# A change to a kernel

A Trainium2 kernel in raw Bass. Each change is traced through the code before it is run; then its result is given, and at the end why.

## The inputs

From the reference program:

~~~python
D_MODEL = 1024
BATCH = 1
SEQ = 256
DEPTH = 1
DEC_BATCH = 1
DEC_SEQ = 1024
PAST_LEN = 512
GRID_W = 64
D_CONV = 512
CONV_WIDTH = 31
N_HEADS_NA = 8
HEAD_DIM = 64
D_ATTN = N_HEADS_NA * HEAD_DIM
NA_ROWS_MAX = 8
NA_COLS = 16
N_EXPERTS = 16
D_EXPERT = 2048
EC_CAPACITY = 2
N_MOD = 6
EPS = 1e-6
D_IN = 2 * D_CONV + 3 * D_ATTN + 2 * D_MODEL
kernel_name = "hybrid_conformer_natten_ec_diffusion_step"
_drawn_inputs = setup_inputs
def setup_inputs(seed: int = 0) -> dict:
    key = jax.random.key(seed)
    ks = jax.random.split(key, 24)
    def nrm(k, shape, scale):
        return jax.random.normal(k, shape, jnp.float32) * scale
    L = DEPTH
    return {
        'x_prompt': nrm(ks[0], (BATCH, SEQ, D_MODEL), 1.0),
        'x_sample': nrm(ks[1], (DEC_BATCH, DEC_SEQ, D_MODEL), 1.0),
        'cache_ctx_k': nrm(ks[2], (DEC_BATCH, L, PAST_LEN, N_HEADS_NA, HEAD_DIM), 1.0),
        'cache_ctx_v': nrm(ks[3], (DEC_BATCH, L, PAST_LEN, N_HEADS_NA, HEAD_DIM), 1.0),
        'c': nrm(ks[4], (DEC_BATCH, D_MODEL), 1.0),
        'c_ctx': nrm(ks[5], (D_MODEL,), 1.0),
        'w_ada': nrm(ks[6], (L, D_MODEL, N_MOD * D_MODEL), 0.5 * D_MODEL ** -0.5),
        'b_ada': nrm(ks[7], (L, N_MOD * D_MODEL), 0.02),
        'norm1_g': 1.0 + nrm(ks[8], (L, D_MODEL), 0.02),
        'w_in': nrm(ks[9], (L, D_MODEL, D_IN), D_MODEL ** -0.5),
        'conv_dw_w': nrm(ks[10], (L, CONV_WIDTH, D_CONV), CONV_WIDTH ** -0.5),
        'conv_dw_b': nrm(ks[11], (L, D_CONV), 0.02),
        'conv_ln_g': 1.0 + nrm(ks[12], (L, D_CONV), 0.02),
        'conv_ln_b': nrm(ks[13], (L, D_CONV), 0.02),
        'w_conv_pw': nrm(ks[14], (L, D_CONV, D_MODEL), D_CONV ** -0.5),
        'na_rpb': nrm(ks[15], (L, N_HEADS_NA, 2 * NA_ROWS_MAX - 1, 2 * NA_COLS - 1), 0.1),
        'w_attn_o': nrm(ks[16], (L, D_ATTN, D_MODEL), D_ATTN ** -0.5),
        'w_out': nrm(ks[17], (L, D_MODEL, D_MODEL), D_MODEL ** -0.5),
        'norm2_g': 1.0 + nrm(ks[18], (L, D_MODEL), 0.02),
        'w_router': nrm(ks[19], (L, D_MODEL, N_EXPERTS), D_MODEL ** -0.5),
        'w_gate_e': nrm(ks[20], (L, N_EXPERTS, D_MODEL, D_EXPERT), D_MODEL ** -0.5),
        'w_up_e': nrm(ks[21], (L, N_EXPERTS, D_MODEL, D_EXPERT), D_MODEL ** -0.5),
        'w_down_e': nrm(ks[22], (L, N_EXPERTS, D_EXPERT, D_MODEL), D_EXPERT ** -0.5),
        'final_g': 1.0 + nrm(ks[23], (D_MODEL,), 0.02),
    }
def setup_inputs(seed=0):
    import zlib
    import numpy as np
    out = dict(_drawn_inputs(seed))
    spreads = {}
    factors = {'cache_ctx_k': 6.553,
     'cache_ctx_v': 5.582,
     'norm1_g': 3.104,
     'conv_dw_b': 8.0,
     'conv_ln_g': 8.0,
     'conv_ln_b': 8.0,
     'na_rpb': 174.183,
     'norm2_g': 7.209,
     'final_g': 23.729}
    for name, (base, spread) in spreads.items():
        noise = np.random.default_rng([zlib.crc32(name.encode()), seed]).standard_normal(out[name].shape)
        drawn = base * np.exp(spread * noise) if base else spread * noise
        out[name] = __import__('jax').numpy.asarray(drawn.astype(out[name].dtype))
    for name, factor in factors.items():
        out[name] = (out[name] * factor).astype(out[name].dtype)
    return out
~~~

## The kernel

This version passes the check below. Parts that the changes do not touch are left out, as marked.

~~~python
from contextlib import ExitStack
import numpy as np
import concourse.bass as bass
from concourse import mybir
ALU = mybir.AluOpType
ACT = mybir.ActivationFunctionType
F32 = mybir.dt.float32
U32 = mybir.dt.uint32
AX_X = mybir.AxisListType.X
ds = bass.ds
P = 128
D = 1024
KD = D // P
TS, TP = 1024, 256
T = TS + TP
NT = T // P
GRID_W = 64
ROWS = TS // GRID_W
PAST = 512
DC = 512
KC = DC // P
TAPS = 31
PAD = TAPS // 2
DH = 64
HEADS = 8
NE = 16
DE = 2048
KE = DE // P
CAP_S, CAP_P = 2 * TS // NE, 2 * TP // NE
CAP = CAP_S + CAP_P
EPS = 1e-6
MASKED = -1e30
RPB_R, RPB_C = 15, 31
SLOTS = 14
TOK = [(0, 512), (512, 512), (1024, 256)]
GLU_W = TS + TP + 4 * PAD
GLU_AT = [PAD, PAD + 512, TS + 3 * PAD]
CONV_W = GLU_W - 2 * PAD
CONV_AT = [0, 512, TS + 2 * PAD]
PAIRS = []
# ... lines 41 to 44 left out
def window_masks():
    q = np.arange(P) % GRID_W
    start = np.clip(q - 8, 0, GRID_W - 16)[:, None]
    kc = np.arange(GRID_W)[None, :]
    col = np.where((kc >= start) & (kc < start + 16), 0.0, MASKED).astype(np.float32)
    m = np.repeat(col[:, None, :], 10, axis=1)
    m[GRID_W:, 1, :] = MASKED
    m[:GRID_W, 9, :] = MASKED
    return np.ascontiguousarray(m)
def backbone(nc, A, O):
    ctx = ExitStack()
    with ctx:
        def sem(name):
            return ctx.enter_context(nc.semaphore(name))
        arena = ctx.enter_context(nc.sbuf_tensor("arena", [P, 53120], F32))
        def at(off, *dims):
            n = int(np.prod(dims))
            v = arena[:, off:off + n]
            if len(dims) == 1:
                return v
            names = "abcd"[:len(dims)]
            return v.rearrange(f"p ({' '.join(names)}) -> p {' '.join(names)}",
                               **{k: d for k, d in zip(names, dims)})
        bank = [ctx.enter_context(nc.psum_tensor(f"bank{i}", [P, 512], F32)) for i in range(8)]
        HT, CONV, GLU = 0, 10240, 15480
        Q, K, V = 21400, 26520, 31640
        R = 36760
        hT = at(HT, KD, T)
        conv = at(CONV, KC, CONV_W)
        glu = at(GLU, KC, GLU_W)
        qT = at(Q, KC, T)
# ... lines 76 to 86 left out
        S = at(R + 4096, 2, 576)
        Pr = at(R + 5248, 2, 1088)
        PT = at(R + 7424, 2, 1152)
        qz = at(R + 9728, 4, P)
        kraw = at(R + 4096, PAST // P, DC)
        kst = at(R + 6144, 2, DC)
        merged = at(K, KD, T)
        wm = [at(R + 3072 * i, 24, P) for i in range(2)]
        gs = at(R + 6144, 2, 2, 512)
        mt = at(R + 8192, 2, 2, 512)
        wo = at(HT, KD, D)
        x1 = at(R, NT, D)
        g1row = at(20480, 2, D)
        mt6 = at(22528, 2, 512)
        h2T = at(K, KD, T)
        slot = [at(4096 * i, 16, 256) for i in range(6)]
# ... lines 103 to 112 left out
        C = R + 10240
        def const(*dims):
            nonlocal C
            v = at(C, *dims)
            C += int(np.prod(dims))
            return v
# ... lines 119 to 128 left out
        marks = const(16)
# ... lines 130 to 136 left out
        GP = 2 * 32 + NE
        vals, valsR, idxu = const(P), const(P), const(P)
        idxf, idxfR = const(P), const(P)
        half_off = const(1)
        rows, dwr = at(C, P), at(C + P, DC)
        modrow = at(C + P + DC, 2, 256)
        braw = at(C, 2, SLOTS, GRID_W)
        mask = at(C + 2 * SLOTS * GRID_W, 10, GRID_W)
        diag = at(C, 2, P)
        affT = const(T)
        work = at(C, TS // 2)
        aff80 = at(C + TS // 2, 4, GP)
        affT_scr = affT[:, 0:D]
        lgT = affT[0:NE, :]
        C += T
        assert C <= 53120, C
        CV = dict(c=0, ctx=8, n1=16, n2=24, bada=32, dwb=80, lng=84, lnb=88)
        sh1, sc1, g1c, sh2, sc2, g2c = (mod[:, 8 * i:8 * i + 8, :] for i in range(6))
        xhat = nc.dram_tensor("xhat", (T, D), F32, kind="Internal").ap()
        yacc = nc.dram_tensor("yacc", (T, D), F32, kind="Internal").ap()
        RP = 64
        NR = HEADS * RPB_R * RPB_C
        rpbp = nc.dram_tensor("rpbp", (RP + NR + RP,), F32, kind="Internal")
# ... lines 160 to 172 left out
        wm_in = [sem(f"wm_in{i}") for i in range(2)]
# ... lines 174 to 189 left out
        ln_sum, ln_mid, ln_sq, ln_var, ln_std, ln_norm, ln_done = (
            sem(n) for n in ("ln_sum", "ln_mid", "ln_sq", "ln_var", "ln_std", "ln_norm", "ln_done"))
        bias_ok, qz_ok = sem("bias_ok"), sem("qz_ok")
        s_ready, s_added, nmax_ok, p_ok = sem("s_ready"), sem("s_added"), sem("nmax_ok"), sem("p_ok")
        tg_ready, tg_act, tg_dve, o_ready, o_done = sem("tg_ready"), sem("tg_act"), sem("tg_dve"), sem("o_ready"), sem("o_done")
        m_ready, m_sig, m_done = sem("m_ready"), sem("m_sig"), sem("m_done")
        g1_diag, g1_ps, g1_ok = sem("g1_diag"), sem("g1_ps"), sem("g1_ok")
        o6_ready, o6_done, x1_ok, sq6, std6, xs6 = (sem(n) for n in ("o6_ready", "o6_done", "x1_ok", "sq6", "std6", "xs6"))
        x_in6 = sem("x_in6")
        t6_ready, t6_act, t6_dve = sem("t6_ready"), sem("t6_act"), sem("t6_dve")
        lg_ready, ex_in, ex_ok, aff_ok, aT_ready, aT_ok, topk_ok, kt_ready, kt_ok = (
            sem(n) for n in ("lg_ready", "ex_in", "ex_ok", "aff_ok", "aT_ready", "aT_ok", "topk_ok", "kt_ready", "kt_ok"))
        xhat_out, state_out, y_out = sem("xhat_out"), sem("state_out"), sem("y_out")
# ... lines 203 to 210 left out
        m_free, vv_ready, e_loc, s_part, sum_ok, rinv_ok = (sem(n) for n in ("m_free", "vv_ready", "e_loc", "s_part", "sum_ok", "rinv_ok"))
        rinv6, router, q_ok = sem("rinv6"), sem("router"), sem("q_ok")
        UNITS = []
# ... lines 214 to 217 left out
        NU = len(UNITS)
        LOCAL_UNITS = 2 * len(PAIRS)
        def blocks(u):
            qt, tok, nr, _, _ = UNITS[u]
            if nr == 0:
                return [[(b * P, P, ("v", tok // P + b)) for b in range(TP // P)]]
            g = [[(b * P, P, ("v", tok // P + b)) for b in range(4)],
                 [(576 + b * P, P, ("c", b)) for b in range(4)]]
            if nr == 9:
                g.append([(512, GRID_W, ("v", tok // P + 4))])
            return g
        GROUPS = []
        def order():
            out = [("S", 0)]
            for u in range(NU):
                if u + 1 < NU:
                    out.append(("S", u + 1))
                if u >= 1:
                    out.append(("V", u - 1))
                out.append(("T", u))
                if u >= 3 and u % 2:
                    out.append(("O", (u - 3) // 2))
            out += [("V", NU - 1), ("O", NU // 2 - 1)]
            return out
        ORDER = order()
# ... lines 243 to 247 left out
        NG = len(GROUPS)
        assert NG % 3 == 0, NG
        BY_DVE = [k == "P" and g == 0 for k, _, g in GROUPS]
        NG_DVE, NG_ACT = sum(BY_DVE), NG - sum(BY_DVE)
        def group_done_at(eng, hh, par, i):
            n = sum(x == BY_DVE[i] for x in BY_DVE[:i + 1])
            if BY_DVE[i]:
                eng.wait_ge(tg_dve, hh * (2 * NG_DVE) + (par * NG_DVE + n))
            else:
                eng.wait_ge(tg_act, hh * (2 * NG_ACT) + (par * NG_ACT + n))
        def groups_before(eng, hh, par):
            eng.wait_ge(tg_dve, hh * (2 * NG_DVE) + par * NG_DVE)
            eng.wait_ge(tg_act, hh * (2 * NG_ACT) + par * NG_ACT)
        block = ctx.enter_context(nc.Block())
        def tile_groups():
            return [(c, tc) for tc in range(3) for c in range(KD)]
        @block.sync
        def _(sp):
            def vec(name, row):
                n = int(np.prod(A[name].shape)) // P
                flat = A[name]
                while len(flat.shape) > 1:
                    flat = flat[0]
                sp.dma_start(rows[row:row + n, :], flat.rearrange("(k p) -> k p", p=P)).then_inc(rows_in, 16)
# ... lines 272 to 275 left out
            def ws_load(s, src, n0, n1):
                sp.dma_start(ws[s][:, :, 0:P], src[:, :, ds(n0, P)]).then_inc(ws_in[s], 16)
                sp.dma_start(ws[s][:, :, P:2 * P], src[:, :, ds(n1, P)]).then_inc(ws_in[s], 16)
# ... lines 279 to 308 left out
            def load_bias(hp):
                for h in range(2):
                    for half in range(2):
                        off = RP + (1 - half) * RPB_C + 15 - (GRID_W - 1)
                        src = bass.AP(rpbp, off + (2 * hp + h) * RPB_R * RPB_C,
                                      [[1, GRID_W], [RPB_C, SLOTS], [1, GRID_W]])
                        sp.dma_start(braw[64 * half:64 * half + 64, h, :, :], src).then_inc(bias_in, 16)
            sp.wait_ge(rpb_done, 48)
            sp.wait_ge(ada_copied, 26)
# ... lines 318 to 328 left out
            sp.wait_ge(o_done, 4 * NU // 2)
            sp.wait_ge(tg_act, 4 * NG_ACT)
            sp.wait_ge(tg_dve, 4 * NG_DVE)
            sp.wait_ge(state_out, 32)
            def wm_load(s, n0):
                for k0, nk, src in ((0, 8, w_in[:, :, ds(n0 + 2560, P)]), (8, 8, w_in[:, :, ds(n0 + 3584, P)]),
                                    (16, 4, w_pw[:, :, ds(n0, P)]), (20, 4, w_ao[:, :, ds(n0, P)])):
                    sp.dma_start(wm[s][:, k0:k0 + nk, :], src).then_inc(wm_in[s], 16)
            sp.wait_ge(vv_ready, 4 * NU)
            wm_load(0, 0)
            wm_load(1, P)
            with sp.Fori(0, 3) as i:
                for s in range(2):
                    sp.wait_ge(m_ready, i * 6 + 3 * (s + 1))
                    wm_load(s, i * 256 + (256 + P * s))
            sp.wait_ge(m_ready, 24)
            sp.dma_start(wo, w_out).then_inc(wo_in, 16)
            sp.wait_ge(m_done, 24)
            sp.dma_start(x1[:, 0:8, :], A["x_sample"][0].rearrange("(t p) d -> p t d", p=P)).then_inc(x_in6, 16)
            sp.dma_start(x1[:, 8:10, :], A["x_prompt"][0].rearrange("(t p) d -> p t d", p=P)).then_inc(x_in6, 16)
            def expert_load(e, c):
                s = (c + 2) % 6
                if c < 8:
                    sp.dma_start(slot[s][:, 0:8, :], w_g[e, :, :, 256 * c:256 * c + 256]).then_inc(slot_in[s], 16)
                    sp.dma_start(slot[s][:, 8:16, :], w_u[e, :, :, 256 * c:256 * c + 256]).then_inc(slot_in[s], 16)
                else:
                    n = 256 * (c - 8)
                    sp.dma_start(slot[s][:, 8:16, :], w_d[e, :, 8:16, n:n + 256]).then_inc(slot_in[s], 16)
                    sp.dma_start(slot[s][:, 0:8, :], w_d[e, :, 0:8, n:n + 256]).then_inc(slot_in[s], 16)
            for c in range(3):
                expert_load(0, c)
            def x1_store(t):
                sp.wait_ge(x1_ok, 2 * t + 2)
                sp.dma_start(yacc[P * t:P * t + P, :], x1[:, t, :]).then_inc(x1_out[t // 4], 16)
            def xhat_store(t):
                sp.wait_ge(xs6, t + 1)
                sp.dma_start(xhat[P * t:P * t + P, :], x1[:, t, :]).then_inc(xhat_out, 16)
# ... lines 366 to 378 left out
            def second_half(e):
                for c in range(6, 12):
                    sp.wait_ge(gu_ready, e * 16 + 2 * (c - 5))
                    expert_load(e, c)
# ... lines 383 to 443 left out
            def gather(e):
                pool.wait_ge(gidx_ok, e + 1)
                if not isinstance(e, int):
                    pool.wait_ge(tin_ready, e * 16)
                pool.sem_inc(pool_turn, 1)
                for i, cap in enumerate((CAP_S, CAP_P)):
                    nc.gpsimd.indirect_dma_start(
                        out=xg[0:cap, i, :], out_offset=None, in_=xhat,
                        in_offset=bass.IndirectOffsetOnAxis(ap=gidx[0:cap, i:i + 1].bitcast(U32), axis=0)).then_inc(gathered, 16)
# ... lines 453 to 466 left out
        def _(pe):
            def mm(out, lhsT, rhs, start, stop):
                return nc.tensor.matmul(out, lhsT, rhs, start=start, stop=stop)
            def tr(out, in_, n):
                return nc.tensor.transpose(out, in_, ident[0:n, 0:n])
# ... lines 472 to 479 left out
            def ada(s, b):
                for k in range(KD):
                    last = mm(bank[b][0:2, 0:256], cs[:, k, :], ws[s][:, k, :], k == 0, k == KD - 1)
                last.then_inc(ada_ready, 1)
            def ada_turn(b, n):
                pe.wait_ge(ada_row, n)
                for half in range(2):
                    last = mm(bank[b][:, 256 + 2 * half:258 + 2 * half], modrow[0:2, b - 6, P * half:P * half + P],
                              ident[0:2, 0:2], True, True)
                last.then_inc(ada_cols, 1)
            def turn(src, tc, scaled, ready, act_done, dve_done, b0):
                t0, n = TOK[tc]
                for g, (c, _) in list(enumerate(tile_groups()))[KD * tc:KD * tc + KD]:
                    if c == 0:
                        pe.wait_ge(scaled, (t0 + n) // P)
                    if g >= 4:
                        pe.wait_ge(dve_done if g % 2 else act_done, (g - 4) // 2 + 1)
                    for t in range(n // P):
                        last = tr(bank[b0 + g % 4][:, P * t:P * t + P], src[:, t0 // P + t, P * c:P * c + P], P)
                    last.then_inc(ready, 1)
# ... lines 500 to 569 left out
            SL, SC, TB, OB = (0, 1), (2, 3), (4, 5, 6), 7
            def head_pair(t, tile_of, hp):
                return t[:, ds(hp, 1), tile_of].rearrange("p a n -> p (a n)")
            with pe.Fori(0, 2) as hh:
                for par in range(2):
# ... lines 575 to 578 left out
                    for kind, u in ORDER:
                        qt, tok, nr, _, hd = UNITS[min(u, NU - 1)]
                        if kind == "S":
# ... lines 582 to 584 left out
                            if nr:
                                if u >= 1:
                                    pe.wait_ge(s_added, sl_ + u)
                                w = nr * GRID_W // 2
                                for b in range(2):
# ... lines 590 to 623 left out
                            group_done_at(pe, hh, par, gcount - 3)
                            tr(bank[TB[gcount % 3]][:, 0:P], otok[:, u % 2, :], P).then_inc(tg_ready, 1)
                            gcount += 1
                groups_before(pe, hh, 2)
            pe.wait_ge(tg_act, 4 * NG_ACT)
            pe.wait_ge(tg_dve, 4 * NG_DVE)
            with pe.Fori(0, 4) as i:
                for s in range(2):
                    pe.wait_ge(wm_in[s], i * 64 + 64)
                    for tc, (t0, n) in enumerate(TOK):
                        b = 4 * ((3 * s + tc) % 2)
                        pe.wait_ge(m_free, i * 6 + (3 * s + tc + 1))
                        for which, k0, nk, src, c0 in ((0, 0, 8, hT, t0), (1, 8, 8, hT, t0), (2, 16, 4, conv, CONV_AT[tc]), (3, 20, 4, qT, t0)):
                            for k in range(nk):
                                last = mm(bank[b + which][:, 0:n], wm[s][:, k0 + k, :], src[:, k, c0:c0 + n], k == 0, k == nk - 1)
                        last.then_inc(m_ready, 1)
            for cnd in range(2):
                for c in range(KD):
                    n = cnd * KD + c
                    pe.wait_ge(g1_diag, n + 1)
                    if c == 0:
                        pe.wait_ge(m_done, 24)
                    last = mm(bank[4 + 2 * cnd + c // 4][:, P * (c % 4):P * (c % 4) + P], ones, diag[:, n % 2, :], True, True)
                    last.then_inc(g1_ps, 1)
            pe.wait_ge(wo_in, 16)
            def out_tile(t):
                for h in range(2):
                    n = 2 * t + h
                    if n >= 4:
                        pe.wait_ge(o6_done, n - 3)
                    for k in range(KD):
                        last = mm(bank[n % 4][:, :], merged[:, k, P * t:P * t + P], wo[:, k, 512 * h:512 * h + 512], k == 0, k == KD - 1)
                    last.then_inc(o6_ready, 1)
            def router_logits(tc):
                t0, n = TOK[tc]
                pe.wait_ge(t6_act, 4 * (tc + 1))
                pe.wait_ge(t6_dve, 4 * (tc + 1))
                pe.wait_ge(o6_done, 17 + tc)
                for k in range(KD):
                    last = mm(bank[tc][0:NE, 0:n], wr[:, k, :], h2T[:, k, t0:t0 + n], k == 0, k == KD - 1)
                last.then_inc(lgT_ready, 1)
# ... lines 665 to 688 left out
            last.then_inc(kt_ready, 1)
            def gathered_in(e, before):
                pe.wait_ge(gathered, 32 * e + 32)
                if before is not None:
                    pe.wait_ge(hid_ok, before * 16 + 16)
                for c in range(KD):
                    tr(bank[4 + c // 4][:, P * (c % 4):P * (c % 4) + P], xg[:, 0, P * c:P * c + P], P).then_inc(tin_ready, 1)
                for c in range(KD):
                    tr(bank[6][:, CAP_P * c:CAP_P * c + CAP_P], xg[0:CAP_P, 1, P * c:P * c + P], CAP_P).then_inc(tin_ready, 1)
# ... lines 698 to 734 left out
        def _(act):
            A_ = nc.scalar.activation
# ... lines 737 to 739 left out
            def ada_row_copy(b, n):
                act.wait_ge(ada_ready, n)
                A_(modrow[0:2, b - 6, :], bank[b][0:2, 0:256], ACT.Copy).then_inc(ada_row, 1)
            def ada_copy(b, n, tile0):
                act.wait_ge(ada_cols, n)
                A_(modraw[:, ds(tile0, 2), :], bank[b][:, 256:260].rearrange("p (a c) -> p a c", c=2), ACT.Copy).then_inc(ada_copied, 1)
# ... lines 746 to 760 left out
            def ada_steps(tc, n, tile0):
                if tc:
                    ada_copy(5 + tc, n + tc, tile0 + 2 * (tc - 1))
                if tc < 2:
                    ada_row_copy(6 + tc, n + (tc + 1))
            def leave(dst, tc_, Ac, Bc, ready, done):
                for g, (c, tc) in enumerate(tile_groups()):
                    if g % 2 == 0 and tc == tc_:
                        t0, n = TOK[tc]
                        cnd = 1 if tc == 2 else 0
                        act.wait_ge(ready, g + 1)
                        A_(dst[:, c, t0:t0 + n], bank[4 + g % 4][:, 0:n], ACT.Identity, bias=Bc[:, c, cnd:cnd + 1],
                           scale=Ac[:, c, cnd:cnd + 1]).then_inc(done, 1)
# ... lines 774 to 801 left out
            def squares(tc):
                t0, n = TOK[tc]
                c0 = CONV_AT[tc]
                act.wait_ge(ln_mid, 4 * (tc + 1))
                A_(sq[tc % 2][:, :, 0:n], conv[:, :, c0:c0 + n], ACT.Square).then_inc(ln_sq, 1)
            def deviation(tc):
                t0, n = TOK[tc]
                act.wait_ge(ln_var, tc + 1)
                A_(rs[:, t0:t0 + n], bank[2 * tc + 1][:, 0:n], ACT.Sqrt, bias=eps, scale=1.0 / DC).then_inc(ln_std, 1)
            def cached_keys(h):
                act.wait_ge(kc_ready, h + 1)
                A_(kcT[:, h, :], bank[6 + h % 2][:, :], ACT.Copy).then_inc(kc_done, 1)
            squares(0)
            for t in range(2):
                act.wait_ge(ks_ready, t + 1)
                A_(kst[:, t, :], bank[6 + t][:, :], ACT.Copy).then_inc(ks_done, 1)
            squares(1)
            cached_keys(0)
# ... lines 820 to 834 left out
            SC, TB = (2, 3), (4, 5, 6)
# ... lines 836 to 843 left out
            with act.Fori(0, 2) as hh:
                for par in range(2):
                    hp = hh * 2 + par
                    su = hh * (2 * NU) + par * NU
                    for kind, n in plan:
                        if kind == "E":
# ... lines 850 to 857 left out
                            if nr:
                                act.wait_ge(s_added, hh * (2 * LOCAL_UNITS) + (par * LOCAL_UNITS + u + 1))
                                A_(Pr[:, u % 2, 0:nr * GRID_W], S[:, u % 2, 0:nr * GRID_W], ACT.Exp, bias=nmx[:, u % 2:u % 2 + 1],
                                   accum_out=sums[:, u % 4, 0:1]).then_inc(e_loc, 1)
# ... lines 862 to 866 left out
                        elif not BY_DVE[n]:
# ... lines 868 to 870 left out
                            if what == "O":
                                A_(qT[:, ds(hp, 1), P * m:P * m + P].rearrange("p a n -> p (a n)"), src[:, 0:P], ACT.Copy).then_inc(tg_act, 1)
                            else:
                                if m >= 2:
                                    act.wait_ge(vv_ready, su + (m - 1))
                                blk = blocks(m)[g]
                                A_(PT[0:blk[0][1], m % 2, 512 * g:512 * g + P * len(blk)], src[0:blk[0][1], 0:P * len(blk)], ACT.Copy).then_inc(tg_act, 1)
            with act.Fori(0, 4) as i:
                for s in range(2):
                    for tc, (t0, n) in enumerate(TOK):
                        m = 3 * s + tc
                        act.wait_ge(m_ready, i * 6 + (m + 1))
                        act.wait_ge(m_free, i * 6 + (m + 1))
                        for g in range(2):
                            last = A_(gs[:, m % 2, g, 0:n], bank[4 * (m % 2) + g][:, 0:n], ACT.Sigmoid)
                            last.then_inc(m_sig, 1)
            for cnd in range(2):
                for h in range(2):
                    act.wait_ge(g1_ps, 8 * cnd + 4 * h + 4)
                    A_(g1row[:, cnd, 512 * h:512 * h + 512], bank[4 + 2 * cnd + h][:, :], ACT.Copy).then_inc(g1_ok, 1)
            def norms(tc):
                t0, t1 = TOK[tc][0] // P, sum(TOK[tc]) // P
                for t in range(t0, t1):
                    act.wait_ge(x1_ok, 2 * t + 2)
                    if t:
                        act.wait_ge(sq6, t)
                    A_(affT_scr, x1[:, t, :], ACT.Square, accum_out=ss[:, t:t + 1]).then_inc(sq6, 1)
                act.wait_ge(sq6, t1)
                A_(std[:, t0:t1], ss[:, t0:t1], ACT.Sqrt, bias=eps, scale=1.0 / D).then_inc(std6, 1)
            def logits_copy(tc):
                t0, n = TOK[tc]
                act.wait_ge(lgT_ready, tc + 1)
                A_(lgT[:, t0:t0 + n], bank[tc][0:NE, 0:n], ACT.Copy).then_inc(lgT_ok, 1)
            norms(0)
            norms(1)
# ... lines 906 to 914 left out
            act.wait_ge(aT_ready, 1)
            A_(affT[0:GP, 0:TS // 2], bank[0][0:GP, :], ACT.Copy).then_inc(aT_ok, 1)
            def xe_leave(e):
                for c in range(KD):
                    act.wait_ge(tin_ready, e * 16 + (8 if c >= 0 else 0))
                    A_(xeT[:, c, 0:CAP_S], bank[4 + c // 4][:, P * (c % 4):P * (c % 4) + P], ACT.Identity,
                       bias=sh2[:, c, 0:1], scale=A2[:, c, 0:1]).then_inc(xe_act, 1)
            xe_leave(0)
            with act.Fori(0, NE) as e:
# ... lines 924 to 929 left out
                for d in range(KD):
                    act.wait_ge(y_ready, e * 8 + (d + 1))
                    A_(yT[:, d, 0:CAP_S], bank[2 + d % 2][:, 0:CAP_S], ACT.Copy, scale=g2c[:, d, 0:1])
                    A_(yT[:, d, CAP_S:CAP], bank[2 + d % 2][:, CAP_S:CAP], ACT.Copy, scale=g2c[:, d, 1:2]).then_inc(yT_ok, 1)
            for t in range(NT):
                act.wait_ge(yf_in[t], 16)
# ... lines 936 to 942 left out
        def _(dve):
            V_ = nc.vector
            steps = [0]
            def link(ins):
                steps[0] += 1
                ins.then_inc(chain, 1)
                dve.wait_ge(chain, steps[0])
            V_.memset(marks[:, 0:1], 0.0).then_inc(ada_copied, 2)
            V_.memset(marks[:, 1:2], 0.0).then_inc(u_free, 3)
            V_.memset(marks[:, 2:3], 0.0).then_inc(m_free, 2)
            V_.memset(marks[:, 8:9], 0.0).then_inc(qk_free, 3)
            dve.wait_ge(pre, 1)
            V_.tensor_copy(colv, bank[4][:, 0:92]).then_inc(colv_ok, 1)
            dve.wait_ge(pre, 2)
            V_.tensor_copy(dw, bank[5][:, 0:P].rearrange("p (k t) -> p k t", t=32)[:, :, 0:TAPS]).then_inc(dw_ok, 1)
            dve.wait_ge(colv_ok, 1)
            for t in range(NT):
# ... lines 960 to 963 left out
                V_.tensor_tensor_reduce(arena[:, R + 8192:R + 8192 + D], xin[:, t, :], xin[:, t, :], 1.0, 0.0,
                                        ALU.mult, ALU.add, ss[:, t:t + 1]).then_inc(sq1, 1)
            def bcast(col, n):
                return colv[:, col:col + n].unsqueeze(2).to_broadcast((P, n, 2))
            dve.wait_ge(std1, 1)
            link(V_.reciprocal(rstd, std))
            def scale_rows(tc):
                t0, n = TOK[tc]
                for t in range(t0 // P, (t0 + n) // P):
                    V_.tensor_scalar(xin[:, t, :], xin[:, t, :], rstd[:, t:t + 1], None, ALU.mult).then_inc(xs1, 1)
            scale_rows(0)
            for tc, (t0, n) in enumerate(TOK):
                if tc < 2:
                    scale_rows(tc + 1)
                for c in range(1, KD, 2):
                    g = KD * tc + c
                    dve.wait_ge(t1_ready, g + 1)
                    V_.tensor_copy(hT[:, c, t0:t0 + n], bank[g % 4][:, 0:n]).then_inc(t1_dve, 1)
            dve.wait_ge(ada_copied, 10)
            link(V_.tensor_tensor(mod[:, 0:16, :], modraw[:, 0:16, :], bcast(CV["bada"], 16), ALU.add))
            link(V_.scalar_tensor_tensor(out=A1, in0=sc1, scalar=1.0, in1=bcast(CV["n1"], KD), op0=ALU.add, op1=ALU.mult))
            V_.memset(marks[:, 3:4], 0.0).then_inc(mod1_ok, 1)
            dve.wait_ge(t1_dve, 12)
            for tc, (t0, n) in enumerate(TOK):
                cnd = 1 if tc == 2 else 0
                for c in range(1, KD, 2):
                    V_.tensor_scalar(hT[:, c, t0:t0 + n], hT[:, c, t0:t0 + n], A1[:, c, cnd:cnd + 1], sh1[:, c, cnd:cnd + 1],
                                     ALU.mult, ALU.add).then_inc(h_dve, 1)
            def leave(dst, tc_, Ac, Bc, ready, done):
                for g, (c, tc) in enumerate(tile_groups()):
                    if g % 2 and tc == tc_:
                        t0, n = TOK[tc]
                        cnd = 1 if tc == 2 else 0
                        dve.wait_ge(ready, g + 1)
                        V_.tensor_scalar(dst[:, c, t0:t0 + n], bank[4 + g % 4][:, 0:n], Ac[:, c, cnd:cnd + 1], Bc[:, c, cnd:cnd + 1],
                                         ALU.mult, ALU.add).then_inc(done, 1)
            dve.wait_ge(pads, 1)
            with dve.Fori(0, 2) as i:
                for jj in range(2):
                    for tc, (t0, n) in enumerate(TOK):
                        m = 3 * jj + tc
                        dve.wait_ge(sg_ok, i * 6 + (m + 1))
                        V_.tensor_tensor(glu[:, ds(i * 2 + jj, 1), GLU_AT[tc]:GLU_AT[tc] + n].rearrange("p a n -> p (a n)"),
                                         bank[2 * tc][:, 0:n], sg[:, m % 2, 0:n], ALU.mult).then_inc(u_free, 1)
            dve.wait_ge(u_free, 15)
            base = steps[0]
            with dve.Fori(0, KC) as k:
                def row(t, off, w):
                    return t[:, ds(k, 1), off:off + w].rearrange("p a n -> p (a n)")
                V_.tensor_scalar(row(conv, 0, CONV_W), row(glu, 0, CONV_W), row(dw, 0, 1),
                                 colv[:, ds(k + CV["dwb"], 1)], ALU.mult, ALU.add).then_inc(chain, 1)
                for t in range(1, TAPS):
                    dve.wait_ge(chain, k * TAPS + (base + t))
# ... lines 1017 to 1039 left out
            SL, SC, TB, OB = (0, 1), (2, 3), (4, 5, 6), 7
# ... lines 1041 to 1048 left out
            NL = 3
            base = steps[0]
            with dve.Fori(0, 2) as hh:
                for par in range(2):
# ... lines 1053 to 1056 left out
                    for kind, n in plan:
                        if kind == "M":
# ... lines 1059 to 1064 left out
                            if nr:
                                w = nr * GRID_W // 2
                                V_.tensor_reduce(mx[:, u % 2, 2:3], sc_bank[:, 0:PAST], AX_X, ALU.max).then_inc(s_part, 1)
                                for b in range(2):
                                    bt = bias[par][hd][0][:, sl - 1:sl - 1 + nr, :] if nr == 8 else bias[par][hd][1]
                                    bt = bt.rearrange("p a n -> p (a n)")[:, b * w:b * w + w]
                                    V_.tensor_tensor_reduce(S[:, u % 2, b * w:b * w + w], bank[SL[b]][:, 0:w], bt, 1.0, MASKED,
                                                            ALU.add, ALU.max, mx[:, u % 2, b:b + 1]).then_inc(s_added if b else s_part, 1)
                                dve.wait_ge(s_added, hh * (2 * LOCAL_UNITS) + (par * LOCAL_UNITS + u + 1))
                                V_.tensor_reduce(nmx[:, u % 2:u % 2 + 1], mx[:, u % 2, 0:3], AX_X, ALU.max, negate=True).then_inc(nmax_ok, 1)
                            else:
                                V_.tensor_reduce(nmx[:, u % 2:u % 2 + 1], sc_bank[:, 0:TP], AX_X, ALU.max, negate=True).then_inc(nmax_ok, 1)
                        if kind == "G":
# ... lines 1078 to 1084 left out
                            if UNITS[m][2]:
                                V_.tensor_tensor(rsum[:, m % 4:m % 4 + 1], sums[:, m % 4, 0:1], sums[:, m % 4, 1:2], ALU.add).then_inc(sum_ok, 1)
                            else:
                                V_.tensor_copy(rsum[:, m % 4:m % 4 + 1], sums[:, m % 4, 1:2]).then_inc(sum_ok, 1)
# ... lines 1089 to 1095 left out
                                dve.wait_ge(tg_ready, hh * (2 * NG) + (par * NG + GROUPS.index(("O", m - 2, 0)) + 1))
                            for hd in range(2):
                                u = n - 1 + hd
                                last = V_.tensor_scalar(otok[:, m % 2, DH * hd:DH * hd + DH], bank[OB][:, DH * hd:DH * hd + DH],
                                                        rinv[:, u % 4:u % 4 + 1], None, ALU.mult)
                            last.then_inc(o_done, 1)
            with dve.Fori(0, 4) as i:
                for s in range(2):
                    for tc, (t0, n) in enumerate(TOK):
                        m = 3 * s + tc
                        dve.wait_ge(m_sig, i * 12 + 2 * (m + 1))
                        for g in range(2):
                            last = V_.tensor_tensor(mt[:, m % 2, g, 0:n], bank[4 * (m % 2) + 2 + g][:, 0:n], gs[:, m % 2, g, 0:n],
                                                    ALU.mult)
                        last.then_inc(m_free, 1)
                        dve.wait_ge(m_free, i * 6 + (m + 3))
                        V_.tensor_tensor(merged[:, ds(i * 2 + s, 1), t0:t0 + n].rearrange("p a n -> p (a n)"),
                                         mt[:, m % 2, 0, 0:n], mt[:, m % 2, 1, 0:n], ALU.add).then_inc(m_done, 1)
            dve.wait_ge(mod2_ok, 1)
            for cnd in range(2):
                for c in range(KD):
                    n = cnd * KD + c
                    if n >= 2:
                        dve.wait_ge(g1_ps, n - 1)
                    V_.tensor_scalar(diag[:, n % 2, :], ident, g1c[:, c, cnd:cnd + 1], None, ALU.mult).then_inc(g1_diag, 1)
            dve.wait_ge(g1_ok, 4)
            dve.wait_ge(x_in6, 32)
            def residual(t):
                cnd = 0 if t < TS // P else 1
                for h in range(2):
                    n = 2 * t + h
                    dve.wait_ge(o6_ready, n + 1)
                    cols = slice(512 * h, 512 * h + 512)
                    V_.tensor_tensor(mt6[:, n % 2, :], bank[n % 4][:, :], g1row[:, cnd, cols], ALU.mult).then_inc(o6_done, 1)
                    dve.wait_ge(o6_done, n + 1)
                    V_.tensor_tensor(x1[:, t, cols], x1[:, t, cols], mt6[:, n % 2, :], ALU.add).then_inc(x1_ok, 1)
            def normalise(tc):
                t0, t1 = TOK[tc][0] // P, sum(TOK[tc]) // P
                dve.wait_ge(std6, tc + 1)
                V_.reciprocal(rstd[:, t0:t1], std[:, t0:t1]).then_inc(rinv6, 1)
                dve.wait_ge(rinv6, tc + 1)
                dve.wait_ge(x1_out[tc], 16 * (t1 - t0))
                for t in range(t0, t1):
                    V_.tensor_scalar(x1[:, t, :], x1[:, t, :], rstd[:, t:t + 1], None, ALU.mult).then_inc(xs6, 1)
            for t in range(5):
                residual(t)
# ... lines 1142 to 1152 left out
            def rlink(ins):
                rt[0] += 1
                ins.then_inc(router, 1)
                dve.wait_ge(router, rt[0])
# ... lines 1157 to 1163 left out
            rlink(V_.tensor_reduce(small[:, 0, 0:NT], lgp, AX_X, ALU.max))
            V_.tensor_tensor(lg, lgp, small[:, 0, 0:NT].unsqueeze(2).to_broadcast((P, NT, NE)), ALU.subtract).then_inc(ex_in, 1)
            dve.wait_ge(ex_ok, 1)
            rlink(V_.tensor_reduce(small[:, 1, 0:NT], aff, AX_X, ALU.add))
# ... lines 1168 to 1204 left out
            def column(dst, e, done):
                V_.tensor_copy(dst[:, 0:1], iTu[:, 0, ds(e, 1)])
                V_.tensor_copy(dst[0:CAP_P, 1:2], iTu[0:CAP_P, 1, ds(e, 1)]).then_inc(done, 1)
            def xe_leave(e):
                dve.wait_ge(tin_ready, e * 16 + 16)
                for c in range(KD):
                    V_.tensor_scalar(xeT[:, c, CAP_S:CAP], bank[6][:, CAP_P * c:CAP_P * c + CAP_P], A2[:, c, 1:2], sh2[:, c, 1:2],
                                     ALU.mult, ALU.add).then_inc(xe_dve, 1)
# ... lines 1213 to 1236 left out
_OUTS = {"y_prompt": (1, TP, D), "y_sample": (1, TS, D), "state_k": (1, 1, TP, HEADS, DH), "state_v": (1, 1, TP, HEADS, DH)}
def kernel(**inputs):
# ... lines 1239 to 1243 left out
    for name, a in dict(inputs, window_masks=window_masks()).items():
        a = np.ascontiguousarray(a)
        arrays[f"in_{name}"] = a
        ins[name] = nc.dram_tensor(f"in_{name}", a.shape, mybir.dt.from_np(a.dtype), kind="ExternalInput").ap()
    for name, shape in _OUTS.items():
        outs[name] = nc.dram_tensor(f"out_{name}", shape, F32, kind="ExternalOutput").ap()
# ... lines 1250 to 1253 left out
~~~

## The check

Each version is built for the chip and then run in the instruction-level simulator with its race detector on. The run must end, and the outputs must be finite and agree with the reference within bounds. A version can fail by a data race, a semaphore race, a deadlock, NaN or inf, wrong values, a read of memory that it has not written, or a refusal by the build. The simulator fills memory that was never written with NaN and refuses most reads of bytes that still belong to an earlier tile.

## Change 1, to the kernel above

~~~diff
--- before.py
+++ after.py
@@ -5,6 +5,7 @@
 ALU = mybir.AluOpType
 ACT = mybir.ActivationFunctionType
 F32 = mybir.dt.float32
+F32R = mybir.dt.float32r
 U32 = mybir.dt.uint32
 AX_X = mybir.AxisListType.X
 ds = bass.ds
@@ -56,6 +57,7 @@
     with ctx:
         def sem(name):
             return ctx.enter_context(nc.semaphore(name))
+        arena_at = -(-nc.sbuf_base // 32) * 32
         arena = ctx.enter_context(nc.sbuf_tensor("arena", [P, 53120], F32))
         def at(off, *dims):
             n = int(np.prod(dims))
@@ -65,6 +67,9 @@
             names = "abcd"[:len(dims)]
             return v.rearrange(f"p ({' '.join(names)}) -> p {' '.join(names)}",
                                **{k: d for k, d in zip(names, dims)})
+        def rounded_at(name, off, *dims):
+            v = nc.alloc_sbuf_tensor_at(name, [P, int(np.prod(dims))], F32R, offset=arena_at + 4 * off)
+            return v[:, :].rearrange("p (a b) -> p a b", a=dims[0])
         bank = [ctx.enter_context(nc.psum_tensor(f"bank{i}", [P, 512], F32)) for i in range(8)]
         HT, CONV, GLU = 0, 10240, 15480
         Q, K, V = 21400, 26520, 31640
@@ -92,8 +97,10 @@
         kst = at(R + 6144, 2, DC)
         merged = at(K, KD, T)
         wm = [at(R + 3072 * i, 24, P) for i in range(2)]
-        gs = at(R + 6144, 2, 2, 512)
-        mt = at(R + 8192, 2, 2, 512)
+        w_up = [rounded_at(f"w_up{i}", R + 6144 + 2048 * i, 16, P) for i in range(2)]
+        w_down = [rounded_at(f"w_down{i}", R + 3072 * i, 16, P) for i in range(2)]
+        h_up = [rounded_at(f"h_up{q}", GLU + 1024 * q, 2, 512) for q in range(KD // 2)]
+        h_down = [rounded_at(f"h_down{q}", HT + 2 * T * q, 2, T) for q in range(KD // 2)]
         wo = at(HT, KD, D)
         x1 = at(R, NT, D)
         g1row = at(20480, 2, D)
@@ -142,7 +149,8 @@
         modrow = at(C + P + DC, 2, 256)
         braw = at(C, 2, SLOTS, GRID_W)
         mask = at(C + 2 * SLOTS * GRID_W, 10, GRID_W)
-        diag = at(C, 2, P)
+        gs = [at(GLU + 4096, 2, 512), at(C, 2, 512)]
+        diag = at(C + D, 2, P)
         affT = const(T)
         work = at(C, TS // 2)
         aff80 = at(C + TS // 2, 4, GP)
@@ -193,6 +201,7 @@
         s_ready, s_added, nmax_ok, p_ok = sem("s_ready"), sem("s_added"), sem("nmax_ok"), sem("p_ok")
         tg_ready, tg_act, tg_dve, o_ready, o_done = sem("tg_ready"), sem("tg_act"), sem("tg_dve"), sem("o_ready"), sem("o_done")
         m_ready, m_sig, m_done = sem("m_ready"), sem("m_sig"), sem("m_done")
+        wh_ok, wl_ok, hh_ok, hl_ok = sem("wh_ok"), sem("wl_ok"), sem("hh_ok"), sem("hl_ok")
         g1_diag, g1_ps, g1_ok = sem("g1_diag"), sem("g1_ps"), sem("g1_ok")
         o6_ready, o6_done, x1_ok, sq6, std6, xs6 = (sem(n) for n in ("o6_ready", "o6_done", "x1_ok", "sq6", "std6", "xs6"))
         x_in6 = sem("x_in6")
@@ -337,13 +346,18 @@
             sp.wait_ge(vv_ready, 4 * NU)
             wm_load(0, 0)
             wm_load(1, P)
-            with sp.Fori(0, 3) as i:
-                for s in range(2):
-                    sp.wait_ge(m_ready, i * 6 + 3 * (s + 1))
-                    wm_load(s, i * 256 + (256 + P * s))
+            for tc in range(3):
+                with sp.Fori(0, 3) as i:
+                    for s in range(2):
+                        sp.wait_ge(m_ready, i * 2 + (8 * tc + s + 1))
+                        wm_load(s, i * 256 + (256 + P * s))
+                if tc < 2:
+                    for s in range(2):
+                        sp.wait_ge(m_ready, 8 * tc + 7 + s)
+                        wm_load(s, P * s)
             sp.wait_ge(m_ready, 24)
             sp.dma_start(wo, w_out).then_inc(wo_in, 16)
-            sp.wait_ge(m_done, 24)
+            sp.wait_ge(m_done, 26)
             sp.dma_start(x1[:, 0:8, :], A["x_sample"][0].rearrange("(t p) d -> p t d", p=P)).then_inc(x_in6, 16)
             sp.dma_start(x1[:, 8:10, :], A["x_prompt"][0].rearrange("(t p) d -> p t d", p=P)).then_inc(x_in6, 16)
             def expert_load(e, c):
@@ -627,22 +641,31 @@
                 groups_before(pe, hh, 2)
             pe.wait_ge(tg_act, 4 * NG_ACT)
             pe.wait_ge(tg_dve, 4 * NG_DVE)
-            with pe.Fori(0, 4) as i:
-                for s in range(2):
-                    pe.wait_ge(wm_in[s], i * 64 + 64)
-                    for tc, (t0, n) in enumerate(TOK):
-                        b = 4 * ((3 * s + tc) % 2)
-                        pe.wait_ge(m_free, i * 6 + (3 * s + tc + 1))
-                        for which, k0, nk, src, c0 in ((0, 0, 8, hT, t0), (1, 8, 8, hT, t0), (2, 16, 4, conv, CONV_AT[tc]), (3, 20, 4, qT, t0)):
-                            for k in range(nk):
-                                last = mm(bank[b + which][:, 0:n], wm[s][:, k0 + k, :], src[:, k, c0:c0 + n], k == 0, k == nk - 1)
+            for tc, (t0, n) in enumerate(TOK):
+                with pe.Fori(0, 4) as i:
+                    for s in range(2):
+                        pe.wait_ge(wm_in[s], i * 64 + (256 * tc + 64))
+                        pe.wait_ge(m_free, i * 2 + (8 * tc + s + 1))
+                        for which, k0, src, c0 in ((2, 16, conv, CONV_AT[tc]), (3, 20, qT, t0)):
+                            for k in range(KC):
+                                mm(bank[4 * s + which][:, 0:n], wm[s][:, k0 + k, :], src[:, k, c0:c0 + n], k == 0, k == KC - 1)
+                        pe.wait_ge(wl_ok, i * 2 + (8 * tc + s + 1))
+                        pe.wait_ge(hl_ok, 4 * (tc + 1))
+                        for which in range(2):
+                            out = bank[4 * s + which][:, 0:n]
+                            for k in range(KD):
+                                w_hi, w_lo = w_up[s][:, 8 * which + k, :], w_down[s][:, 8 * which + k, :]
+                                h_hi, h_lo = h_up[k // 2][:, k % 2, 0:n], h_down[k // 2][:, k % 2, t0:t0 + n]
+                                mm(out, w_hi, h_hi, k == 0, False)
+                                mm(out, w_hi, h_lo, False, False)
+                                last = mm(out, w_lo, h_hi, False, k == KD - 1)
                         last.then_inc(m_ready, 1)
             for cnd in range(2):
                 for c in range(KD):
                     n = cnd * KD + c
                     pe.wait_ge(g1_diag, n + 1)
                     if c == 0:
-                        pe.wait_ge(m_done, 24)
+                        pe.wait_ge(m_done, 26)
                     last = mm(bank[4 + 2 * cnd + c // 4][:, P * (c % 4):P * (c % 4) + P], ones, diag[:, n % 2, :], True, True)
                     last.then_inc(g1_ps, 1)
             pe.wait_ge(wo_in, 16)
@@ -875,15 +898,36 @@
                                     act.wait_ge(vv_ready, su + (m - 1))
                                 blk = blocks(m)[g]
                                 A_(PT[0:blk[0][1], m % 2, 512 * g:512 * g + P * len(blk)], src[0:blk[0][1], 0:P * len(blk)], ACT.Copy).then_inc(tg_act, 1)
-            with act.Fori(0, 4) as i:
-                for s in range(2):
-                    for tc, (t0, n) in enumerate(TOK):
-                        m = 3 * s + tc
-                        act.wait_ge(m_ready, i * 6 + (m + 1))
-                        act.wait_ge(m_free, i * 6 + (m + 1))
-                        for g in range(2):
-                            last = A_(gs[:, m % 2, g, 0:n], bank[4 * (m % 2) + g][:, 0:n], ACT.Sigmoid)
-                            last.then_inc(m_sig, 1)
+            def weight_hi(s, loads):
+                act.wait_ge(wm_in[s], loads)
+                A_(w_up[s], wm[s][:, 0:16, :], ACT.Copy).then_inc(wh_ok, 1)
+            def sigmoids(s, n, before):
+                act.wait_ge(m_ready, before + 1)
+                act.wait_ge(m_done, before + 1)
+                for g in range(2):
+                    A_(gs[s][:, g, 0:n], bank[4 * s + g][:, 0:n], ACT.Sigmoid).then_inc(m_sig, 1)
+            act.wait_ge(s_added, 4 * LOCAL_UNITS)
+            act.wait_ge(tg_act, 4 * NG_ACT)
+            def h_hi(tc):
+                t0, n = TOK[tc]
+                for q in range(KD // 2):
+                    A_(h_up[q][:, :, 0:n], hT[:, 2 * q:2 * q + 2, t0:t0 + n], ACT.Copy).then_inc(hh_ok, 1)
+            h_hi(0)
+            weight_hi(0, 64)
+            weight_hi(1, 64)
+            for tc, (t0, n) in enumerate(TOK):
+                with act.Fori(0, 3) as i:
+                    for s in range(2):
+                        sigmoids(s, n, i * 2 + (8 * tc + s))
+                        weight_hi(s, i * 64 + (256 * tc + 128))
+                sigmoids(0, n, 8 * tc + 6)
+                if tc < 2:
+                    weight_hi(0, 256 * tc + 320)
+                    act.wait_ge(m_ready, 8 * tc + 8)
+                    h_hi(tc + 1)
+                sigmoids(1, n, 8 * tc + 7)
+                if tc < 2:
+                    weight_hi(1, 256 * tc + 320)
             for cnd in range(2):
                 for h in range(2):
                     act.wait_ge(g1_ps, 8 * cnd + 4 * h + 4)
@@ -950,6 +994,7 @@
             V_.memset(marks[:, 0:1], 0.0).then_inc(ada_copied, 2)
             V_.memset(marks[:, 1:2], 0.0).then_inc(u_free, 3)
             V_.memset(marks[:, 2:3], 0.0).then_inc(m_free, 2)
+            V_.memset(marks[:, 9:10], 0.0).then_inc(m_done, 2)
             V_.memset(marks[:, 8:9], 0.0).then_inc(qk_free, 3)
             dve.wait_ge(pre, 1)
             V_.tensor_copy(colv, bank[4][:, 0:92]).then_inc(colv_ok, 1)
@@ -1099,18 +1144,38 @@
                                 last = V_.tensor_scalar(otok[:, m % 2, DH * hd:DH * hd + DH], bank[OB][:, DH * hd:DH * hd + DH],
                                                         rinv[:, u % 4:u % 4 + 1], None, ALU.mult)
                             last.then_inc(o_done, 1)
-            with dve.Fori(0, 4) as i:
-                for s in range(2):
-                    for tc, (t0, n) in enumerate(TOK):
-                        m = 3 * s + tc
-                        dve.wait_ge(m_sig, i * 12 + 2 * (m + 1))
-                        for g in range(2):
-                            last = V_.tensor_tensor(mt[:, m % 2, g, 0:n], bank[4 * (m % 2) + 2 + g][:, 0:n], gs[:, m % 2, g, 0:n],
-                                                    ALU.mult)
-                        last.then_inc(m_free, 1)
-                        dve.wait_ge(m_free, i * 6 + (m + 3))
-                        V_.tensor_tensor(merged[:, ds(i * 2 + s, 1), t0:t0 + n].rearrange("p a n -> p (a n)"),
-                                         mt[:, m % 2, 0, 0:n], mt[:, m % 2, 1, 0:n], ALU.add).then_inc(m_done, 1)
+            def weight_lo(s, tiles):
+                dve.wait_ge(wh_ok, tiles)
+                V_.tensor_tensor(w_down[s], wm[s][:, 0:16, :], w_up[s].bitcast(F32), ALU.subtract).then_inc(wl_ok, 1)
+            def gated(s, t0, n, c, before):
+                for g in range(2):
+                    dve.wait_ge(m_sig, before * 2 + (g + 1))
+                    last = V_.tensor_tensor(gs[s][:, g, 0:n], bank[4 * s + 2 + g][:, 0:n], gs[s][:, g, 0:n], ALU.mult)
+                last.then_inc(m_free, 1)
+                dve.wait_ge(m_free, before + 3)
+                V_.tensor_tensor(merged[:, ds(c, 1), t0:t0 + n].rearrange("p a n -> p (a n)"),
+                                 gs[s][:, 0, 0:n], gs[s][:, 1, 0:n], ALU.add).then_inc(m_done, 1)
+            def h_lo(tc):
+                t0, n = TOK[tc]
+                for q in range(KD // 2):
+                    dve.wait_ge(hh_ok, 4 * tc + q + 1)
+                    V_.tensor_tensor(h_down[q][:, :, t0:t0 + n], hT[:, 2 * q:2 * q + 2, t0:t0 + n],
+                                     h_up[q][:, :, 0:n].bitcast(F32), ALU.subtract).then_inc(hl_ok, 1)
+            h_lo(0)
+            weight_lo(0, 1)
+            weight_lo(1, 2)
+            for tc, (t0, n) in enumerate(TOK):
+                with dve.Fori(0, 3) as i:
+                    for s in range(2):
+                        gated(s, t0, n, i * 2 + s, i * 2 + (8 * tc + s))
+                        weight_lo(s, i * 2 + (8 * tc + s + 3))
+                gated(0, t0, n, 6, 8 * tc + 6)
+                if tc < 2:
+                    weight_lo(0, 8 * tc + 9)
+                    h_lo(tc + 1)
+                gated(1, t0, n, 7, 8 * tc + 7)
+                if tc < 2:
+                    weight_lo(1, 8 * tc + 10)
             dve.wait_ge(mod2_ok, 1)
             for cnd in range(2):
                 for c in range(KD):
~~~

### Trace

Step 1. The diff, hunk by hunk.
- `F32R` is named. `arena_at` rounds `nc.sbuf_base` up to 32. `rounded_at` makes F32R tensors at `arena_at + 4 * off`.
- `gs`, `mt` in R go. New are `w_up` (R+6144, 2×2048), `w_down` (R+3072i, 2048 each), `h_up` (GLU, 4×1024) and `h_down` (HT, 4×2560).
- `gs` becomes two buffers, GLU+4096 and C. `diag` moves to C+1024.
- Four semaphores are added: `wh_ok, wl_ok, hh_ok, hl_ok`.
- SP: the token chunk becomes the outer loop and weights reload per chunk. `m_done` target is 26.
- PE: loops reordered; banks 4s+2, 4s+3 stay fp32, while banks 4s, 4s+1 take three F32R products per k.
- ACT: high parts of weights and h, then sigmoids. DVE: low parts, the gating in place, and a memset giving `m_done` 2.

Step 2. Addresses in words. HT is 0–10240, CONV 10240–15480, GLU 15480–20840 (4×1340), Q from 21400, K+V 26520–36760, R=36760. `h_up` is 15480–19576, `gs[0]` 19576–20600, both within GLU. `h_down[q]` starts at 2560q, exactly `hT[:, 2q:2q+2]`. `w_down[s]` starts at R+3072s and covers exactly `wm[s][:, 0:16]`. `w_up` ends at R+10240, where C starts. `gs[1]` plus `diag` is 1280 words, exactly `affT`. No arena growth.
Does `arena_at` match the arena's true address? It is read immediately before the arena's allocation. The allocator's rounding is not printed; the SBUF padding of 32 bytes is an assumption of the builder, and no printed line contradicts it.

Step 3. Is GLU free when ACT writes `h_up`? What lives there in attention is partly left out: kernel. ACT waits `s_added >= 4 * LOCAL_UNITS` and `tg_act >= 4 * NG_ACT`. `s_added` gets one increment per local unit, over 2×2 passes, so the first wait covers DVE's last read of the bias. The second follows ACT's own last O copy, which follows PE's final transpose, and PE matmuls complete in program order, so its earlier reads are over. The same point covers `braw`, under `gs[1]`, because bias building precedes the S additions that use it. The old `hT` readers on PE are also past. For the visible users the region is free.

Step 4. `w_up` covers the tails of Pr, PT, qz. ACT writes after `wm_in[s] >= 64`. SP issues those loads only after `o_done`, `tg_act`, `tg_dve`, `state_out` and `vv_ready >= 4 * NU`. The last readers there are ordered by those waits.

Step 5. Weight loads. Each adds 4×16=64. Slot 0 at tc=0: loads 1 to 4 for tiles 0, 2, 4, 6; PE waits 64, 128, 192, 256. At tc=1, i=0 PE waits 320. SP reloads after `m_ready >= i*2 + 8tc+s+1`: tile 0 gives 1, tile 1 gives 2, and column offsets are 256+128s. At chunk end it waits 8tc+7+s, which is 7 and 8, and loads offset 128s. Tile 23 is the last, with no load after. Since the next load of a slot needs a tile whose own load had landed in full, could the shared `wm_in` be met by a mix of loads? Each target is the sum of everything issued so far on that semaphore, so only full landing meets it.

Step 6. ACT's `weight_hi` counts. Start: 64, 64. In the loop, i=0: 128 at tc=0; i=2: 256. After it, `256 * tc + 320` is load 4tc+5, the next chunk's first. `wh_ok` counts tiles: 2 at start, then tile j+2 gives j+3. DVE's `weight_lo` waits i*2+8tc+s+3 = j+3, then 8tc+9 and 8tc+10. For tc=0 the loop ends at 8, then 9, 10; for tc=1 it reaches 16, then 17, 18; tc=2 ends at 24. PE wants `wl_ok >= j+1`, up to 24. The numbers agree.
Overwriting `w_up[s]` for tile j+2 follows `sigmoids(s, …, j)`, which waited `m_ready >= j+1`. PE's reads, and DVE's subtract behind `wl_ok`, are past.

Step 7. In-place subtracts. `weight_lo` writes the bytes of `wm[s][:, 0:16]` after ACT's read (`wh_ok`); PE meanwhile may read `wm[s]` blocks 16–19 only, which are different bytes. PE's reads of blocks 0–15 go through `w_down` after `wl_ok`. `w_up` and `h_up` are written as F32R by ACT before DVE reads them as F32 through `bitcast`. `w_down` and `h_down` are written by DVE as F32R, so both matmul operands have a producer in that type. Output widths are 512 or 256 fp32, one bank at most.

Step 8. Chunk change of h. After tile 6, ACT runs `weight_hi(0, 320)`, waits `m_ready >= 8`, then `h_hi(1)` overwrites `h_up`; PE has ended tile 7. DVE after tile 6 runs `weight_lo(0, 9)`, then `h_lo(1)` with `hh_ok` 5 to 8, giving `hl_ok` 8; PE at tc=1 waits 8. At tc=2 it waits 12, and `h_lo(2)` gives 12. `h_down` columns t0..t0+n are private to a chunk.
Can it lock? PE's tile 7 needs `m_free >= 8`, that is tile 5, plus `wl_ok` 8, produced in loop i=2. Neither depends on `h_hi(1)`. Load 5 of slot 0 needs `m_ready` 7, already given. Then `sigmoids(1)` of tile 7 needs `m_done >= 8` = 2+6, tiles 0–5. PE's tile 8 needs `m_free` 9 = 2+7 (tile 6), `wl_ok` 9 and `hl_ok` 8, all without tile 7's gating. `weight_lo(1, 10)` comes after tile 7 gating, and tile 9 needs it; tile 7 is ready. No cycle appears.

Step 9. Gating. `sigmoids` for tile j waits `m_done >= j+1`: tile 0 meets the memset's 2, tile 2 wants 3, meaning tile 0's sum, the last read of `gs[0]`. DVE waits `m_sig` 2j+1, then 2j+2, so product 0 reads bank 4s+2 while ACT may read 4s+1: separate banks. Products land in place; `m_free >= j+3` equals 2+j+1, so the addition waits for the second product, behind which the first stands in DVE's FIFO, with no increment of its own. The second product's increment comes after product 0 in that FIFO, so the wait on it closes product 0 too. PE's tile j+2 waits `m_free >= j+3`, after every reader of its four banks. `m_done` total 2+24 = 26 matches both printed waits. A wait on `m_done` in left-out lines cannot be excluded, and is not guessed at.

Step 10. PSUM accumulation. Bank 4s+2 and 4s+3 groups start at k==0 and stop at k==3. In banks 4s, 4s+1 only the first product of k=0 has start, the last of k=7 stop; one group is open per bank at a time, and the Trainium skill has the start flag clear only that bank. hi·hi + hi·lo + lo·hi drops only lo·lo, so the values should hold.

Step 11. After the loop. `g1row` (20480–22528) overlaps `gs[0]`'s last 120 words; ACT writes it after `g1_ps`, and PE issues that after `m_done` 26, so DVE has finished. Expert slots 2–4 (8192–20480) and x1 (R–R+10240) load after SP's `m_done` 26. `wo` (0–8192) lands on `h_down` after `m_ready` 24. `affT_scr` (C to C+1024) now misses `diag`; `lgT` reaches `diag` only after PE's logits, later than its diag matmuls. All ordered.

Step 12. No fault was met. The riskiest access is ACT's first `h_up` write into GLU, closed by the `s_added` and `tg_act` waits; next is the aliasing through `arena_at`, which rests on the builder. The forecast is a pass, with the left-out lines and the F32R build checks as the residual doubt.

Verdict before the run: it passes the check (chance of passing: 77 in 100).

### Result

The version passed the check.

## Why change 1 passed

A near version read memory that it had not written, or went out of bounds:

~~~text
RuntimeError: Attempt to read data for sbuf tensor h_whole_55 (id: 13) accessed memory that's potentially conflicting with
  - arena (line 61, 
~~~

From that version to this one (the hunks that bear on the fault; 2 others are left out):

~~~diff
--- before.py
+++ after.py
@@ -68,6 +68,6 @@
             return v.rearrange(f"p ({' '.join(names)}) -> p {' '.join(names)}",
                                **{k: d for k, d in zip(names, dims)})
-        def rounded_at(name, off, *dims, dtype=F32R):
-            v = nc.alloc_sbuf_tensor_at(name, [P, int(np.prod(dims))], dtype, offset=arena_at + 4 * off)
+        def rounded_at(name, off, *dims):
+            v = nc.alloc_sbuf_tensor_at(name, [P, int(np.prod(dims))], F32R, offset=arena_at + 4 * off)
             return v[:, :].rearrange("p (a b) -> p a b", a=dims[0])
         bank = [ctx.enter_context(nc.psum_tensor(f"bank{i}", [P, 512], F32)) for i in range(8)]
@@ -100,7 +100,6 @@
         w_up = [rounded_at(f"w_up{i}", R + 6144 + 2048 * i, 16, P) for i in range(2)]
         w_down = [rounded_at(f"w_down{i}", R + 3072 * i, 16, P) for i in range(2)]
-        h_up = rounded_at("h_up", GLU, KD, 512)
-        h_down = rounded_at("h_down", HT, KD, T)
-        h_whole = rounded_at("h_whole", HT, KD, T, dtype=F32)
+        h_up = [rounded_at(f"h_up{q}", GLU + 1024 * q, 2, 512) for q in range(KD // 2)]
+        h_down = [rounded_at(f"h_down{q}", HT + 2 * T * q, 2, T) for q in range(KD // 2)]
         wo = at(HT, KD, D)
         x1 = at(R, NT, D)
@@ -1159,8 +1158,8 @@
             def h_lo(tc):
                 t0, n = TOK[tc]
-                for q in range(2):
-                    dve.wait_ge(hh_ok, 2 * tc + q + 1)
-                    ks = slice(4 * q, 4 * q + 4)
-                    V_.tensor_tensor(h_down[:, ks, t0:t0 + n], h_whole[:, ks, t0:t0 + n], h_up[:, ks, 0:n].bitcast(F32), ALU.subtract).then_inc(hl_ok, 1)
+                for q in range(KD // 2):
+                    dve.wait_ge(hh_ok, 4 * tc + q + 1)
+                    V_.tensor_tensor(h_down[q][:, :, t0:t0 + n], hT[:, 2 * q:2 * q + 2, t0:t0 + n],
+                                     h_up[q][:, :, 0:n].bitcast(F32), ALU.subtract).then_inc(hl_ok, 1)
             h_lo(0)
             weight_lo(0, 1)
~~~

The change lays F32R tensors over bytes that the arena also names, so each read must go through the name under which the bytes were last written. The weakest place is `h_lo`. Its source, the hidden state at `HT`, was written through the arena view `hT`, while its result goes through `h_down` onto the same bytes.

The passing line reads `hT[:, 2 * q:2 * q + 2, t0:t0 + n]`, the name of the writer, and `h_up[q][:, :, 0:n].bitcast(F32)`, which ACT wrote under `h_up`. After chunk 0, `h_down` owns only its own columns; chunk 1 reads `hT` from column 512, still arena data.

The near version declared `h_whole = rounded_at("h_whole", HT, KD, T, dtype=F32)` and read it in `h_lo`, though no printed line writes that name. The message refuses exactly a read of `h_whole` as "potentially conflicting with" `arena`. The rule therefore comes from the message and the check's text: most reads under one tensor name are refused while another name holds the bytes. The message is cut after its first entry, so further owners are not shown. Whether the split into four tensors was also needed is not run. On the chip the bytes would be the same under either name (inferred, not run).

The trace in hindsight. No single step decided it. Step 7 matches writer and reader names for `w_up` and `h_up`, and step 8 keeps chunk columns apart, but neither says that `h_lo` must read `hT` by the arena name.

Step 7 is false in "blocks 16–19 only": PE reads k0 = 16 and k0 = 20, four blocks each, so 16–23; the bytes stay apart from 0–15. Step 4 is false in "the tails of Pr, PT, qz": from R+6144 to R+10240 only `Pr` is cut; `PT` and `qz` lie wholly inside. Step 9 reverses the order in "behind which the first stands": the `g` = 0 product is issued ahead of the `g` = 1 product, and the conclusion needs that order.

Steps 3 and 9 rest partly on left-out lines, and step 2 guessed the base rounding. The pass settles the base rounding and the F32R build checks, and the doubts on left-out lines for the simulator only.

To carry over. When a kernel lays new tensors of another dtype over an existing allocation, check for each read that its bytes were last written under that same tensor name, also where a subtraction writes its result over its own source.
